# Hybrid attention and mLSTM block with gated merge and feed-forward network

A Trainium2 kernel in Tile, and a series of changes to it. Each change is traced through the code, then its result is given.

The kernel runs attention and a chunked mLSTM over 1024 tokens, merges their gated branches, and follows with a gated feed-forward network and a final norm. Several large products use a seven-product scheme: `operand` and `prep` form the block sums, `split` cuts each into a high and a low part, and `product7` accumulates three matmuls per term in PSUM. The down projection walks the seven products in `DORD`, adding their combinations into the residual rows `xo` before `finish` scales and stores them. Many SBUF tiles share the 37 slots of tag `blk`, while smaller tags such as `ev`, `hs`, `wk` and the PSUM tags `mm`, `mb` and `st` rotate over two to seven slots. Tile derives waits from the recorded reads and writes, except between two TensorE instructions on one PSUM tile, which get queue order only; that is enough except across row tiles in one bank, so beside giving each row tile its own PSUM tile what remains to the code is mainly write-before-read order and enough slots.

## The inputs

The reference program's inputs, by name, type and shape:

~~~text
x: float32 [1, 1024, 1024]
norm1_g: float32 [1, 1024]
w_in: float32 [1, 1024, 4360]
conv_w: float32 [1, 4, 512]
conv_b: float32 [1, 512]
i_bias: float32 [1, 4]
f_bias: float32 [1, 4]
mlstm_norm_g: float32 [1, 512]
attn_sinks: float32 [1, 8]
w_attn_branch: float32 [1, 512, 1024]
w_mlstm_branch: float32 [1, 512, 1024]
w_out: float32 [1, 1024, 1024]
norm2_g: float32 [1, 1024]
w_ffn_gate: float32 [1, 1024, 2816]
w_ffn_up: float32 [1, 1024, 2816]
w_ffn_down: float32 [1, 2816, 1024]
final_norm_g: float32 [1024]
~~~

## The kernel

This version passes the check below. Parts that the changes do not touch are left out, as marked.

~~~python
from contextlib import ExitStack
import numpy as np
import concourse.bass as bass
import concourse.tile as tile
from concourse import mybir
from concourse._compat import with_exitstack
F32 = mybir.dt.float32
F32R = mybir.dt.float32r
AF = mybir.ActivationFunctionType
ALU = mybir.AluOpType
PSUM = bass.MemoryType.PSUM
P = 128
S = 1024
D = 1024
FF = 2816
KD = D // P
NF = FF // P
NT = S // P
HALF = 512
EPS = 1e-6
BIG = 3.0e38
BF16 = mybir.dt.bfloat16
C_G1, C_G2, C_G3, C_GM, C_CW, C_CB, C_SINK, C_IB, C_FB, C_SEL, C_HM, C_END = 0, 8, 16, 24, 28, 44, 48, 56, 57, 58, 66, 70
@with_exitstack
def hybrid_block(ctx, tc, xT, xt, par, g3row, cst, abias, w_fm, w_mv, w_br, w_pr, w_dn, out):
    nc = tc.nc
    V, A, G, T = nc.vector, nc.scalar, nc.gpsimd, nc.tensor
    NB, NX = 37, 1032
    cp = ctx.enter_context(tc.tile_pool(name="cp", bufs=1))
    sb = ctx.enter_context(tc.tile_pool(name="sb", bufs=1))
    wp = ctx.enter_context(tc.tile_pool(name="wp", bufs=1))
    wk = ctx.enter_context(tc.tile_pool(name="wk", bufs=3))
    sm = ctx.enter_context(tc.tile_pool(name="sm", bufs=2))
    dr = ctx.enter_context(tc.tile_pool(name="dr", bufs=1, space=bass.MemoryType.DRAM))
    pm = ctx.enter_context(tc.tile_pool(name="pm", bufs=3, space=PSUM))
    ph_a = ExitStack()
    pa = ph_a.enter_context(tc.tile_pool(name="pa", bufs=2, space=PSUM))
    ph_0 = ExitStack()
    p0 = ph_0.enter_context(tc.tile_pool(name="p0", bufs=6))
    def blk(name, dtype=F32, n=1024):
        return sb.tile([P, n], dtype, name=name, tag="blk", bufs=NB)
    def work(name, dtype=F32):
        return wk.tile([P, HALF], dtype, name=name, tag="wk", bufs=3)
    def mm_ps():
        return pm.tile([P, HALF], F32, name="mm", tag="mm", bufs=3)
    def sc_ps():
        return pa.tile([P, HALF], F32, name="sc", tag="sc", bufs=2)
    def tp_ps():
        return pa.tile([P, HALF], F32, name="tp", tag="tp", bufs=2)
    def po_ps():
        return pa.tile([P, HALF], F32, name="po", tag="po", bufs=1)
    lo_eng = [V]
    def split(hi, lo, src, eng=V):
        A.activation(hi, src, AF.Copy)
        eng.tensor_tensor(lo, src, hi.bitcast(F32), ALU.subtract)
    def weights(src, nk, w=P):
        return weights_split(weights_load(src, nk * w), nk, w)
    def weights_load(src, n):
        raw = wp.tile([P, n], F32, name="wraw", tag="wraw", bufs=2)
        nc.sync.dma_start(out=raw, in_=src)
        return raw
    def weights_split(raw, nk, w=P, parts_at=None):
# ... lines 63 to 65 left out
        def part(c):
            hi = wp.tile([P, per * w], F32R, name="whi", tag="whi", bufs=5)
            lo = wp.tile([P, per * w], F32R, name="wlo", tag="wlo", bufs=5)
            split(hi, lo, raw[:, c:c + per * w], lo_eng[0])
            parts.append((hi, lo))
        for c in range(0, n, per * w):
            part(c) if parts_at is None else parts_at.append(lambda c=c: part(c))
        def at(k):
            hi, lo = parts[k // per]
            o = (k % per) * w
            return hi[:, o:o + w], lo[:, o:o + w]
        return at
    def product(ps, terms, between=None):
        n = len(terms)
        for i, (ah, al, bh, bl) in enumerate(terms):
            T.matmul(ps, ah, bh, start=(i == 0), stop=False)
            T.matmul(ps, ah, bl, start=False, stop=False)
            T.matmul(ps, al, bh, start=False, stop=(i == n - 1))
            if i == 1 and between:
                between()
    def hs(h):
        return slice(h * HALF, (h + 1) * HALF)
    def proj(wt, act, nk, h, ps=None, between=None):
        ps = mm_ps() if ps is None else ps
        product(ps, [wt(k) + act(k, h) for k in range(nk)], between)
        return ps
    def pv2(b):
        return b.rearrange("p (h t) -> p h t", h=2)
    prm = cp.tile([P, C_END], F32, name="prm")
    nc.sync.dma_start(out=prm, in_=par)
    ones = cp.tile([P, P], F32, name="ones")
    V.memset(ones, 1.0)
    nhalf = cp.tile([P, 8], F32, name="nhalf")
    V.memset(nhalf, -0.5)
    idn = cp.tile([P, P], F32, name="idn")
    msk = cp.tile([P, P], F32, name="msk")
    selr = cp.tile([64, 8], F32R, name="selr")
    nsink = cp.tile([P, 8], F32, name="nsink")
    Rt = cp.tile([P, S], F32, name="Rt")
    rstd1 = cp.tile([P, NT], F32, name="rstd1")
    def rstd_of(dst, ss, n, nt):
        V.tensor_scalar(dst[:, :nt], ss, 1.0 / n, EPS, ALU.mult, ALU.add)
        G.tensor_tensor(dst[:, :nt], dst[:, :nt], nhalf[:, :nt], ALU.pow)
    def rows_of(dst, rs, c0, ps):
        for t in range(4):
            T.matmul(ps[:, t * P:(t + 1) * P], rs[:, c0 + t:c0 + t + 1].to_broadcast([P, P]), idn, start=True, stop=True)
        A.activation(dst, ps, AF.Copy)
    ones_r = cp.tile([P, P], F32R, name="ones_r")
# ... lines 114 to 118 left out
    xrs = [p0.tile([P, S], F32, name="xr", tag="x", bufs=6) for k in range(4)]
    wr = [wp.tile([P, 1024], F32, name="wraw", tag="wraw", bufs=2) for i in range(2)]
    def load(dst, src, *halves):
        for h in halves or (None,):
            c = slice(0, 1024) if h is None else hs(h)
            nc.sync.dma_start(out=dst[:, c], in_=src[:, c])
# ... lines 125 to 136 left out
    for k in range(KD):
# ... lines 138 to 148 left out
        if k + 4 < KD:
            xr = p0.tile([P, S], F32, name="xr", tag="x", bufs=6)
# ... lines 151 to 156 left out
    ss1 = sm.tile([P, 8], F32, name="ss1", bufs=1)
    for t in range(NT):
        x_ = p0.tile([P, S], F32, name="xt", tag="x", bufs=6)
# ... lines 160 to 219 left out
    ab = sb.tile([P, 2048], BF16, name="ab", tag="blk", bufs=NB)
# ... lines 221 to 224 left out
    pA = ph_a1.enter_context(tc.tile_pool(name="pA", bufs=2))
    o = [[None, None], [None, None]]
    st_a = {}
    def attn_a(n, g):
# ... lines 229 to 232 left out
        sv = pA.tile([P, 4, 256], F32, name="s", bufs=2)
        mx = sm.tile([P, 4], F32, name="mx")
        qs = pA.tile([P, 4, P], F32R, name="qs", bufs=2)
# ... lines 236 to 251 left out
        nm = sm.tile([P, 4], F32, name="nm")
        V.scalar_tensor_tensor(nm, mx, -1.0, nsink[:, sk], ALU.mult, ALU.min)
        es = sm.tile([P, 4], F32, name="es")
        V.tensor_tensor(es, nm, nsink[:, sk], ALU.subtract)
        den = sm.tile([P, 4], F32, name="den")
# ... lines 257 to 265 left out
    def attn_b(n, g):
# ... lines 267 to 274 left out
        for kb in range(k0, 2):
# ... lines 276 to 278 left out
            hi = pA.tile([P, HALF], F32R, name="pth", bufs=3)
            lo = pA.tile([P, HALF], F32R, name="ptl", bufs=3)
# ... lines 281 to 283 left out
    def attn_c(n, g):
# ... lines 285 to 293 left out
        ot = pA.tile([64, HALF], F32, name="ot", bufs=1)
# ... lines 295 to 321 left out
    gt = cp.tile([P, 64], F32, name="gt")
# ... lines 323 to 343 left out
    def silu_qk():
        for i in range(4):
            for h in range(2):
                r = pv2(qk[i // 2][h])[:, i % 2]
                A.activation(r, r, AF.Silu, bias=prm[:, C_CB + i:C_CB + i + 1])
    def run(it, n=1):
        for _ in range(n):
            next(it, None)
    def gate(dst, wt, h, sigmoid=True):
        ps = proj(wt, u_, KD, h)
        V.tensor_tensor(dst, ps, Rt[:, hs(h)], ALU.mult)
        if sigmoid:
            A.activation(dst, dst, AF.Sigmoid)
    gad = dr.tile([KD, P, S], F32, name="gad")
    gmd = dr.tile([KD, P, S], F32, name="gmd")
    od = dr.tile([2, 2, P, S], F32, name="od")
    def ga_items():
        for j in range(KD):
            wt = weights(w_fm[10 + j], KD)
            ga = blk("ga")
            for h in range(2):
                gate(ga[:, hs(h)], wt, h, False)
                if h:
                    nc.sync.dma_start(out=gad[j], in_=ga)
                yield
# ... lines 369 to 385 left out
    nmub = cp.tile([64, HALF], F32R, name="nmub")
    nmu = cp.tile([32, P], F32, name="nmu")
    gtok = cp.tile([P, 160], F32, name="gtok")
    def gates():
# ... lines 390 to 401 left out
        gw = pA.tile([P, NX], F32, name="gw", tag="Y", bufs=2)[:, 0:1024].rearrange("p (a t) -> p a t", a=8)
# ... lines 403 to 410 left out
        row = sm.tile([1, 64], F32, name="row", bufs=1)
        V.tensor_copy(row, pc[0:1, 0:64])
        mpr = sm.tile([1, 36], F32, name="mpr", bufs=1)
# ... lines 414 to 421 left out
        mp = sm.tile([32, 1], F32, name="mp", bufs=1)
# ... lines 423 to 436 left out
        dg = sm.tile([32, 32], F32, name="dg", bufs=1)
# ... lines 438 to 444 left out
        yield
    tz, twi, tenm, tws, tdec = (gtok[:, a * 32:(a + 1) * 32] for a in range(5))
    hT = [None] * 4
    st_m, C = {}, [None]
    def hd(c, w, h):
        return pv2(qk[w][c // 4])[(h % 2) * 64:(h % 2) * 64 + 64, h // 2, (c % 4) * P:(c % 4 + 1) * P]
    def col(c, t_, h):
        return t_[:, c * 4 + h:c * 4 + h + 1]
    def slot(h):
        i = (h % 2) * 2 + h // 2
        return slice(i * P, (i + 1) * P)
    def ml_a(c):
        pw = mm_ps()
        T.matmul(pw, selr[:, c:c + 1].to_broadcast([64, P]), nmub, start=True, stop=True)
        x_ = pA.tile([P, NX], F32, name="wsw", tag="X", bufs=2)
        w_, sw = x_[:, 0:HALF], x_[:, HALF:1024]
        V.tensor_tensor(w_.rearrange("p (h t) -> p h t", h=4), pw.rearrange("p (h t) -> p h t", h=4),
                        msk.unsqueeze(1).to_broadcast([P, 4, P]), ALU.add)
        for h in range(4):
            A.activation(w_[:, slot(h)], w_[:, slot(h)], AF.Exp, bias=col(c, tz, h), scale=1.0)
        for e in range(2):
            psc = sc_ps()
            for i in range(2):
                h = 2 * i + e
                T.matmul(psc[:, i * P:(i + 1) * P], hd(c, 1, h), hd(c, 0, h), start=True, stop=True)
            es_ = slice(e * 256, e * 256 + 256)
            V.scalar_tensor_tensor(sw[:, es_], psc[:, 0:256], 0.125, w_[:, es_], ALU.mult, ALU.mult)
        kw = None
        if c < NT - 1:
            pk = mm_ps()
            for p in range(2):
                T.transpose(pk[:, p * P:(p + 1) * P], pv2(qk[1][c // 4])[:, p, (c % 4) * P:(c % 4 + 1) * P], idn)
            kw = pA.tile([P, 256], F32, name="kw", bufs=2)
            V.tensor_tensor(kw.rearrange("p (h d) -> p h d", h=4), pk[:, 0:256].rearrange("p (h d) -> p h d", h=4),
                            tws[:, c * 4:c * 4 + 4].unsqueeze(2).to_broadcast([P, 4, 64]), ALU.mult)
        st_m[c] = (sw, kw)
    def ml_b(c):
        sw, kw = st_m.pop(c)
        vc = vbv[c // 2][:, c % 2]
        y_ = pA.tile([P, NX], F32, name="num", tag="Y", bufs=2)
        num = y_[:, 0:516].rearrange("p (h v) -> p h v", h=4)
        hn = y_[:, 516:1028]
        Cc = C[0]
        if c > 0:
            for e in range(2):
                pq = tp_ps()
                pqv = pv2(pq[:, 0:258])
                for i in range(2):
                    T.matmul(pqv[:, i], hd(c, 0, 2 * i + e), Cc[e * 64:e * 64 + 64, i], start=True, stop=True)
                for i in range(2):
                    A.activation(num[:, 2 * i + e], pqv[:, i], AF.Copy, scale=col(c, twi, 2 * i + e))
        if c < NT - 1:
            Cn = pA.tile([P, 2, 129], F32, name="C", bufs=2)
            for p in range(2):
                pcc = po_ps() if p == 0 else mm_ps()
                pcv = pv2(pcc[:, 0:258])
                for i in range(2):
                    T.matmul(pcv[:, i], kw[:, p * P:(p + 1) * P], vc[:, 2 * p + i], start=True, stop=True)
                for i in range(2):
                    r = slice(i * 64, i * 64 + 64)
                    if Cc is None:
                        V.tensor_copy(Cn[r, p], pcv[r, i])
                    else:
                        V.scalar_tensor_tensor(Cn[r, p], Cc[r, p], col(c, tdec, 2 * p + i)[r], pcv[r, i], ALU.mult, ALU.add)
            C[0] = Cn
        for p in range(2):
            pn = mm_ps() if p else tp_ps()
            pnv = pv2(pn[:, 0:258])
            for i in range(2):
                T.matmul(pnv[:, i], sw[:, slot(2 * p + i)], vc[:, 2 * p + i], start=True, stop=True)
            if c == 0:
                V.tensor_copy(num[:, 2 * p:2 * p + 2], pnv)
            else:
                V.tensor_tensor(num[:, 2 * p:2 * p + 2], pnv, num[:, 2 * p:2 * p + 2], ALU.add)
        den = sm.tile([P, 4], F32, name="mden")
        V.scalar_tensor_tensor(den, num[:, :, 128], -1.0, num[:, :, 128], ALU.mult, ALU.max)
        V.tensor_tensor(den, den, tenm[:, c * 4:c * 4 + 4], ALU.max)
        V.reciprocal(den, den)
        ssq = sm.tile([P, 4], F32, name="mss")
        for h in range(4):
            A.activation(hn[:, h * P:(h + 1) * P], num[:, h, 0:128], AF.Square, scale=den[:, h:h + 1],
                         accum_out=ssq[:, h:h + 1])
        rstd_of(ssq, ssq, 128, 4)
        V.tensor_tensor(den, den, ssq, ALU.mult)
        for h in range(4):
            V.tensor_scalar(hn[:, h * P:(h + 1) * P], num[:, h, 0:128], den[:, h:h + 1], None, ALU.mult)
        st_m[c, 1] = hn
    def ml_c(c):
        hn = st_m.pop((c, 1))
        if c % 2 == 0:
            hT[c // 2] = blk("hT")
        ph = po_ps()
        for h in range(4):
            T.transpose(ph[:, h * P:(h + 1) * P], hn[:, h * P:(h + 1) * P], idn)
        A.activation(hT[c // 2].rearrange("p (h t) -> p h t", h=4)[:, :, (c % 2) * P:(c % 2 + 1) * P],
                     ph.rearrange("p (h t) -> p h t", h=4), AF.Copy)
    gates_ = gates()
    run(gates_)
    run(gai)
    attn_c(*units[15])
    for h in range(2):
        for p in range(2):
            nc.sync.dma_start(out=od[h, p], in_=o[h][p])
    ph_a1.close()
    pA = ph_a.enter_context(tc.tile_pool(name="pA2", bufs=2))
# ... lines 550 to 552 left out
    PG, PO, PF, PN = 0, 6, 10, 10 + 2 * NP2
    ORDER = (1, 6, 5, 7, 2, 3, 4)
    LA = 4
    def halves(t):
        return t if isinstance(t, list) else (t[:, 0:HALF], t[:, HALF:1024])
    def first_two(n0, *steps):
        return [(n, i) for i2 in steps for n in (n0, n0 + 1) for i in i2]
    SEQ = first_two(PG, (1,), (2,), (5,), (6, 7), (3, 4)) + [(n, i) for n in range(PG + 2, PO) for i in ORDER]
    NSG = len(SEQ)
    for a in (PO, PO + 2, PF):
        SEQ += first_two(a, (1, 5), (6, 7), (2, 3, 4))
    SEQ += [(n, i) for n in range(PF + 2, PN) for i in ORDER]
    fz = {}
    def z_of(n):
        return fz["u" if n < PO else "m" if n < PF else "f"]
    def operand(w, i, kt, R, k=1.0):
        (z11, z12), (z21, z22) = halves(R[2 * kt]), halves(R[2 * kt + 1])
        if i > 3:
            dst, a, b, op = {5: (z11, z11, z12, ALU.subtract), 6: (z11, z22, z11, ALU.add),
                             7: (z12, z12, z22, ALU.subtract), 4: (z21, z21, z11, ALU.subtract)}[i]
            (V if kt % 2 else G).tensor_tensor(dst, a, b, op)
        else:
            dst = {1: z11, 2: z21, 3: z22}[i]
        z = blk("z" + w, F32R)
        split(z[:, 0:HALF], z[:, HALF:1024], dst)
        fz[w][i, kt] = halves(z)
    fz["u"] = {(i, kt): tuple(b[:, hs(h)] for b in u[2 * kt + o_])
               for i, o_, h in ((1, 0, 0), (2, 1, 0), (3, 1, 1)) for kt in range(4)}
    fz["m"], fz["f"] = {}, {}
    U_ = {}
    def u_load(kt, late=False):
        for k in (2 * kt, 2 * kt + 1):
            scale = prm[:, C_G1 + k:C_G1 + k + 1]
            if late:
                U_[k] = [work("xz"), work("xz") if k == 2 * kt else half("xz", "hs", 3)]
                for h in range(2):
                    nc.sync.dma_start(out=U_[k][h], in_=xT[k, :, hs(h)])
                    A.activation(U_[k][h], U_[k][h], AF.Copy, scale=scale)
            else:
                U_[k] = blk("xz")
                nc.sync.dma_start(out=U_[k], in_=xT[k])
                G.tensor_scalar(U_[k], U_[k], scale, 1.0, ALU.mult, ALU.mult)
    ml_a(0)
    run(gai)
    pieces = [lambda kt=kt, i=i: operand("u", i, kt, U_) if i else u_load(kt) for kt in range(2) for i in (0, 5, 6, 7, 4)]
    for c in range(NT):
        if c + 1 < NT:
            ml_a(c + 1)
        if 2 <= c < 7:
            pieces.pop(0)()
        ml_b(c)
        run(gai)
        if c > 0:
            ml_c(c - 1)
        if 2 <= c < 7:
            pieces.pop(0)()
    ml_c(NT - 1)
    run(gai, 16)
    ph_a.close()
    lo_eng[0] = V
    pb = ctx.enter_context(tc.tile_pool(name="pb", bufs=1, space=PSUM))
    pC = ctx.enter_context(tc.tile_pool(name="pC", bufs=1))
    def half(name, tag, bufs):
        return pC.tile([P, HALF], F32, name=name, tag=tag, bufs=bufs)
    def ev_(name):
        return half(name, "ev", 7)
    n_mm = [0]
    def mm_ps():
        n_mm[0] += 1
        return bank(n_mm[0] % 2, 0)
    def st_ps():
        return pb.tile([P, HALF], F32, name="st", tag="st", bufs=2)
    def bank(s, i):
        if i == 3:
            return st_ps()
        if s == 0:
            return pm.tile([P, HALF], F32, name="mm", tag="mm", bufs=3)
        return pb.tile([P, HALF], F32, name="mb", tag="mb", bufs=3)
    raws, hl, sums = {}, {}, {}
    def load_pair(n):
        if n in raws or n >= PN:
            return
        r = [wp.tile([P, 1024], F32, name="wraw", tag="wraw", bufs=2)]
        odd = n < PO and n % 2
        r.append([half("wr2", "hs", 3), half("wr2", "hs", 3)] if odd else blk("wr2"))
        for i in range(2):
            if odd and i:
                for k in range(2):
                    nc.sync.dma_start(out=r[i][k], in_=w_pr[n, i, :, hs(k)])
            else:
                nc.sync.dma_start(out=r[i], in_=w_pr[n, i])
        raws[n] = [x for t in r for x in halves(t)]
    def prep(g):
        n, i = SEQ[g]
        if (n, i) in ((PO, 4), (PO + 1, 4)):
            load_pair(n + 2)
        elif i == 6 and n + 1 not in (PG + 1, PF + 1) and not PO <= n + 1 <= PF:
            load_pair(n + 1)
        x11, x12, x21, x22 = raws[n]
        def s_(k, a, b):
            sums[n, k] = half("s_", "ws", 4)
            G.tensor_tensor(sums[n, k], a, b, ALU.add)
        if i in (5, 6) and (n, 5) not in sums:
            s_(5, x21, x22)
        if i == 6:
            s_(6, sums[n, 5], x11)
        elif i == 7:
            s_(7, x11, x21)
        elif i == 3:
            s_(3, x12, sums[n, 6])
        src = {1: x11, 2: x12, 4: x22}
        hi = wp.tile([P, HALF], F32R, name="whi", tag="whi", bufs=5)
        lo = wp.tile([P, HALF], F32R, name="wlo", tag="wlo", bufs=5)
        split(hi, lo, src[i] if i in src else sums[n, i])
        hl[n, i] = (hi, lo)
    def three(ps, xh, xl, zh, zl, start, stop, more):
        T.matmul(ps, xh, zh, start=start, stop=False, skip_group_check=more)
        T.matmul(ps, xh, zl, start=False, stop=False, skip_group_check=more)
        T.matmul(ps, xl, zh, start=False, stop=stop, skip_group_check=more)
    def seven(ps, n, i, more=False):
        hi, lo = hl.pop((n, i))
        z = z_of(n)
        for kt in range(4):
            c = slice(kt * P, (kt + 1) * P)
            zh, zl = z[i, kt]
            three(ps, hi[:, c], lo[:, c], zh, zl, kt == 0 and not more, kt == 3, more)
    bks, evs = {}, {}
    def product7(n, i, dst, out):
        s = n % 2
        b, e = bks.setdefault(n, {}), evs.setdefault(n, {})
        k = {1: 0, 2: 0, 6: 1, 7: 2, 4: 2, 5: 3, 3: 3}[i]
        more = i in (2, 3, 4)
        if not more:
            b[k] = bank(s, k)
        seven(b[k], n, i, more)
        if i == 1:
            e["v"] = ev_("v")
            A.activation(e["v"], b[0], AF.Copy)
        elif i == 6:
            V.tensor_tensor(e["v"], b[1], e["v"], ALU.subtract)
        elif i == 5:
            e["d5"] = ev_("d5")
            A.activation(e["d5"], b[3], AF.Copy)
        elif i == 7:
            e["w"] = ev_("w")
            V.tensor_tensor(e["w"], b[2], e["v"], ALU.add)
            G.tensor_tensor(e["w"], e["w"], e["d5"], ALU.subtract)
            out(n, 3, e["w"])
        elif i == 2:
            out(n, 0, b[0])
        else:
            ij = 1 if i == 3 else 2
            c = dst(n, ij)
            V.tensor_tensor(c, b[k], e["v"], ALU.subtract if i == 3 else ALU.add)
            out(n, ij, c)
    late = []
    def out_gate(n, ij, c):
        j, h = 2 * n + ij // 2, ij % 2
        dst = c if ij else ev_("c")
        (V if ij in (0, 1) else G).tensor_tensor(dst, c, Rt[:, hs(h)], ALU.mult)
        late.append(lambda: sig_gate(dst, j, h))
    def sig_gate(dst, j, h):
        A.activation(dst, dst, AF.Sigmoid)
        if j >= 4:
            late.append(lambda: nc.sync.dma_start(out=gmd[j - 4, :, hs(h)], in_=dst))
            return
        for q in range(2):
            t = hT[h * 2 + q][:, j * 256:(j + 1) * 256]
            V.scalar_tensor_tensor(t, t, prm[:, C_GM + j:C_GM + j + 1], dst[:, q * 256:(q + 1) * 256], ALU.mult, ALU.mult)
    load_pair(PG)
    u_load(2, True)
    load_pair(PG + 1)
    prep(0)
    prep(1)
    todo_u = [lambda i=i, kt=kt: operand("u", i, kt, U_) for kt in (2, 3) for i in (5, 6, 7, 4)]
    for t in todo_u[:4]:
        t()
    prep(2)
    prep(3)
    u_load(3, True)
    todo_u = todo_u[4:]
    os_, hs_, mg, gmv, wt_y = {}, {}, {}, {}, {}
    def load_o(h, p):
        os_[h, p] = blk("o")
        nc.sync.dma_start(out=os_[h, p], in_=od[h, p])
    def split_o(h, p):
        hi, lo = blk("oh", F32R), blk("ol", F32R)
        split(hi, lo, os_[h, p])
        os_[h, p] = (pv2(hi), pv2(lo))
    def load_g(j):
        for d, src, nm in ((mg, gad, "mg"), (gmv, gmd, "gv")):
            d[j] = blk(nm)
            nc.sync.dma_start(out=d[j], in_=src[j])
    for g in range(NSG):
        n, i = SEQ[g]
        if g + LA < NSG:
            prep(g + LA)
        if g in (0, 1, 3, 8):
            todo_u.pop(0)()
        now = late[:]
        product7(n, i, lambda n, ij: ev_("c"), out_gate)
        for f_ in now:
            late.remove(f_)
            f_()
        if n == PO - 1:
            if i == 1:
                for h in range(2):
                    for p in range(2):
                        load_o(h, p)
                load_g(0)
            elif i in (5, 7, 2, 3):
                k = (5, 7, 2, 3).index(i)
                split_o(k // 2, k % 2)
                if i == 2:
                    wt_y[0] = weights(w_br[0], 4)
    while late:
        late.pop(0)()
    for h in range(2):
        for p in range(2):
            hi, lo = (pv2(blk("hh", F32R)), pv2(blk("hl", F32R)))
            hs_[h, p] = hi, lo
            for q in range(2):
                c = slice(q * 256, (q + 1) * 256)
                split(hi[:, :, c], lo[:, :, c], pv2(hT[h * 2 + q][:, p * HALF:(p + 1) * HALF]))
    o_ = lambda k, h: tuple(b[:, k % 2] for b in os_[h, k // 2])
    h_ = lambda k, h: tuple(b[:, k % 2] for b in hs_[h, k // 2])
    for j in range(KD):
        if j + 1 < KD:
            load_g(j + 1)
        wt = wt_y.get(j) or weights(w_br[j], 4)
        wy = weights(w_br[8 + j], 4)
        if j == KD - 1:
            load_pair(PO)
            load_pair(PO + 1)
            prep(NSG)
            prep(NSG + 1)
# ... lines 789 to 792 left out
        for h in range(2):
            ps = proj(wy, h_, 4, h)
            V.tensor_tensor(gmv[j][:, hs(h)], ps, gmv[j][:, hs(h)], ALU.mult)
            G.tensor_tensor(mg[j][:, hs(h)], gmv[j][:, hs(h)], mg[j][:, hs(h)], ALU.add)
        if j % 2:
            for i in (1, 5):
                operand("m", i, j // 2, mg)
    x2d = dr.tile([NT, P, D], F32, name="x2d")
    hd_ = dr.tile([7, NP2, P, HALF], F32, name="hd_")
    ss2 = cp.tile([P, NT, KD], F32, name="ss2")
    rstd2 = cp.tile([P, 8], F32, name="rstd2")
    F_, xres, later = {}, {}, []
    def to_tokens(xc, j, h):
        pt = bank(j // 2 % 2, 0)
        for t in range(4):
            T.transpose(pt[:, t * P:(t + 1) * P], xc[:, t * P:(t + 1) * P], idn)
        x_ = work("x2")
        for q in range(2):
            c = slice(q * 256, (q + 1) * 256)
            if q == 0:
                A.activation(x_[:, c], pt[:, c], AF.Copy)
            else:
                V.tensor_copy(x_[:, c], pt[:, c])
        for t in range(4):
            c = slice(t * P, (t + 1) * P)
            A.activation(pt[:, c], pt[:, c], AF.Square, accum_out=ss2[:, h * 4 + t, j:j + 1])
        nc.sync.dma_start(out=x2d[h * 4:(h + 1) * 4, :, j * P:(j + 1) * P].rearrange("t p c -> p t c"),
                          in_=x_.rearrange("p (t c) -> p t c", t=4))
    def load_res(n, ij):
        j, h = 2 * (n - PO) + ij // 2, ij % 2
        xres[n, ij] = half("xr", "hs", 3)
        nc.sync.dma_start(out=xres[n, ij], in_=xT[j, :, hs(h)])
    def out_x(n, ij, c):
        j, h = 2 * (n - PO) + ij // 2, ij % 2
        xc = c if ij else ev_("xc")
        (V if ij == 0 else G).tensor_tensor(xc, c, xres.pop((n, ij)), ALU.add)
        if j not in F_:
            F_[j] = blk("f")
        A.activation(F_[j][:, hs(h)], xc, AF.Copy, scale=prm[:, C_G2 + j:C_G2 + j + 1])
        later.append((xc, j, h))
        if len(later) > 2:
            to_tokens(*later.pop(0))
    sgs = {}
    def h_store(p, i, src):
        if i:
            nc.sync.dma_start(out=hd_[i - 1, p], in_=src)
    def h_sums(p, h):
        x11, x21, x12, x22 = (h[k] for k in range(4))
        def s_(i, a, b, op, eng):
            t = half("hs", "hs", 3)
            eng.tensor_tensor(t, a, b, op)
            h_store(p, i, t)
            return t
        s_(7, x11, x21, ALU.subtract, G)
        s1 = s_(5, x21, x22, ALU.subtract, G)
        s2 = s_(6, s1, x11, ALU.subtract, G)
        s_(3, x12, s2, ALU.add, V)
    def dst_h(n, ij):
        return sgs[n][ij] if n % 2 == 0 else ev_("c")
    def out_h(n, ij, c):
        dst = sgs[n][ij]
        if n % 2 == 0:
            (G if ij == 3 else V).tensor_tensor(dst, c, Rt[:, hs(ij % 2)], ALU.mult)
            A.activation(dst, dst, AF.Silu)
        else:
            (V if ij in (0, 2) else G).tensor_tensor(dst, c, dst, ALU.mult)
            h_store((n - PF) // 2, {0: 1, 1: None, 2: 2, 3: 4}[ij], dst)
            if ij == 2:
                h_sums((n - PF) // 2, sgs[n])
    DORD = (1, 5, 2, 3, 6, 7, 4)
    NC_ = 7 * NP2
    LD, LP = 6, 4
    draw, dop, sT, dtm = {}, {}, {}, {}
    def t_at(p):
        if (p // 2) not in sT:
            sT[p // 2] = blk("sT")
        return halves(sT[p // 2])[p % 2]
    def dload(c):
        i, p = DORD[c // NP2], c % NP2
        t = blk("ld")
        draw[c] = t
        nc.sync.dma_start(out=t[:, 0:HALF], in_=hd_[i - 1, p])
        def ld(k, j, dst=None):
            dst = ev_("lz") if dst is None else dst
            nc.sync.dma_start(out=dst, in_=w_dn[2 * p + k, :, hs(j)])
            return dst
        z = t[:, HALF:1024]
        if i in (1, 2, 3):
            ld(*{1: (0, 0), 2: (1, 0), 3: (1, 1)}[i], z)
        elif i == 5:
            dtm[c] = ld(0, 0), ld(0, 1)
        elif i == 7:
            dtm[c] = ld(1, 1), ld(0, 1)
        elif i == 6:
            dtm[c] = (ld(1, 1),)
        else:
            dtm[c] = (ld(1, 0),)
    def dprep(c):
        i, p = DORD[c // NP2], c % NP2
        t = draw.pop(c)
        z, tm = t[:, HALF:1024], dtm.pop(c, None)
        if i == 5:
            G.tensor_tensor(t_at(p), *tm, ALU.add)
            A.activation(z, t_at(p), AF.Copy)
        elif i == 6:
            G.tensor_tensor(t_at(p), tm[0], t_at(p), ALU.add)
            A.activation(z, t_at(p), AF.Copy)
        elif i == 7:
            G.tensor_tensor(z, *tm, ALU.add)
        elif i == 4:
            G.tensor_tensor(z, tm[0], t_at(p), ALU.add)
        hi, lo = blk("xzh", F32R), blk("xzl", F32R)
        split(hi, lo, t)
        dop[c] = hi, lo
    todo = [("m", i, kt, mg) for i in (6, 7, 2, 3, 4) for kt in range(4)]
    early_f = {(PO + 2, 5): [(1, 0)], (PO + 3, 1): [(1, 1)], (PO + 3, 5): [(5, 0)], (PO + 2, 6): [(5, 1)],
               (PO + 2, 7): [(6, 0)], (PO + 3, 6): [(6, 1)], (PO + 3, 7): [(7, 0), (7, 1)], (PO + 2, 2): [(1, 2), (3, 0)],
               (PO + 2, 3): [(3, 1), (5, 2)], (PO + 2, 4): [(6, 2)], (PO + 3, 2): [(1, 3), (7, 2)],
               (PO + 3, 3): [(5, 3)], (PO + 3, 4): [(6, 3), (7, 3)]}
    need = [(n + k, ij) for n in (PO, PO + 2) for k, ijs in ((0, (3,)), (1, (3,)), (0, (0, 1, 2)), (1, (0, 1, 2))) for ij in ijs]
    for _ in range(3):
        load_res(*need.pop(0))
    prep(NSG + 2)
    prep(NSG + 3)
    for g in range(NSG, len(SEQ)):
        n, i = SEQ[g]
        if g + LA < len(SEQ):
            prep(g + LA)
        if n < PF:
            if (n, i) in ((PF - 1, 7), (PF - 1, 2)):
                load_pair(PF + (i == 2))
            product7(n, i, lambda n, ij: ev_("c"), out_x)
            if i in (7, 2, 3, 4) and need:
                load_res(*need.pop(0))
            for i_, kt in early_f.get((n, i), ()):
                operand("f", i_, kt, F_)
            if (n, i) == (PF - 1, 4):
                todo = [("f", 2, kt, F_) for kt in range(4)] + [("f", 3, kt, F_) for kt in (2, 3)]
                todo += [("f", 4, kt, F_) for kt in range(4)]
        else:
            if i == 1 and n % 2 == 0:
                sgs[n] = sgs[n + 1] = [x for _ in range(2) for x in halves(blk("sg"))]
            if (n, i) == (PF, 7):
                for h in range(2):
                    rows_of(Rt[:, hs(h)], rstd2, h * 4, pm.tile([P, HALF], F32, name="mm", tag="mm", bufs=3))
            product7(n, i, dst_h, out_h)
            if later:
                to_tokens(*later.pop(0))
                if not later:
                    V.tensor_reduce(rstd2, ss2, mybir.AxisListType.X, ALU.add)
                    rstd_of(rstd2, rstd2, D, NT)
        if n == PN - 1 and i in (7, 2, 3):
            for c in {7: range(LP), 2: range(2), 3: range(2, LP)}[i]:
                (dload if i == 7 else dprep)(c)
        for _ in range(2):
            if todo:
                operand(*todo.pop(0))
    def dmm(ps, c, t, start, stop, more):
        (xh, zh), (xl, zl) = (halves(x) for x in dop[c])
        ts = slice(t * P, (t + 1) * P)
        three(ps, xh[:, ts], xl[:, ts], zh, zl, start, stop, more)
    def quarters(name):
        return [x for _ in range(2) for x in halves(blk(name))]
    for c in range(LP, LD):
        dload(c)
    g3 = blk("g3")
    nc.sync.dma_start(out=g3, in_=g3row)
    b1, b2 = None, None
    e, xo, ss3 = {}, {}, {}
    def load_x2(t):
        xo[t] = blk("xo")
        nc.sync.dma_start(out=xo[t], in_=x2d[t])
    def add_r(t, d, src):
        V.scalar_tensor_tensor(xo[t][:, hs(d)], src, rstd2[:, t:t + 1], xo[t][:, hs(d)], ALU.mult, ALU.add)
    def square(t, d):
        if t not in ss3:
            ss3[t] = sm.tile([P, 4], F32, name="ss3", bufs=4)
        A.activation(work("junk"), xo[t][:, hs(d)], AF.Square, scale=D ** -0.5, accum_out=ss3[t][:, d:d + 1])
    def finish(t):
        ss = ss3[t]
        rs = ss[:, 3:4]
        V.tensor_scalar(rs, ss[:, 0:1], ss[:, 1:2], EPS, ALU.add, ALU.add)
        G.tensor_tensor(rs, rs, nhalf[:, 0:1], ALU.pow)
        for d in range(2):
            x_ = xo[t][:, hs(d)]
            V.scalar_tensor_tensor(x_, x_, rs, g3[:, hs(d)], ALU.mult, ALU.mult)
            nc.sync.dma_start(out=out[0, t * P:(t + 1) * P, hs(d)], in_=x_)
    def evacuated(i, t, ps):
        if t == 0 and i in (1, 5, 3):
            e[i] = quarters("e")
        if i in (1, 5, 3):
            A.activation(e[i][t], ps, AF.Copy)
        elif i == 2:
            add_r(t, 0, ps)
            square(t, 0)
        elif i == 6:
            v, c12 = e[1][t], e[3][t]
            V.tensor_tensor(v, ps, v, ALU.add)
            V.tensor_tensor(c12, c12, v, ALU.subtract)
            add_r(t, 1, c12)
            square(t, 1)
            if t > 0:
                finish(t - 1)
        elif i == 7:
            w, c22 = e[1][t], e[5][t]
            V.tensor_tensor(w, ps, w, ALU.add)
            V.tensor_tensor(c22, c22, w, ALU.subtract)
            add_r(t + 4, 1, c22)
            add_r(t + 4, 0, w)
            square(t + 4, 1)
        else:
            add_r(t + 4, 0, ps)
            square(t + 4, 0)
            finish(t + 4)
    for q, i in enumerate(DORD):
        more = i in (2, 3)
        if i in (1, 6, 4):
            b1 = [bank(0, t) for t in range(4)]
        elif i in (5, 7):
            b2 = [bank(1, t) for t in range(4)]
        bs = b1 if i in (1, 2, 6, 4) else b2
        if i in (2, 7):
            if i == 7:
                finish(3)
            for t in range(4):
                load_x2(t if i == 2 else t + 4)
        tail = LP if i == 4 else 0
        for p in range(NP2):
            c = q * NP2 + p
            if c + LD < NC_:
                dload(c + LD)
            if c + LP < NC_:
                dprep(c + LP)
            if p < NP2 - tail:
                for t in range(4):
                    dmm(bs[t], c, t, p == 0 and not more, p == NP2 - 1, more)
        for t in range(4):
            for p in range(NP2 - tail, NP2):
                dmm(bs[t], q * NP2 + p, t, False, p == NP2 - 1, more)
            evacuated(i, t, bs[t])
def _layout(i):
    f = np.float32
# ... lines 1035 to 1045 left out
    par[0:32, C_IB] = np.tile(a["i_bias"][0], 8)
    par[0:32, C_FB] = np.tile(a["f_bias"][0], 8)
# ... lines 1048 to 1058 left out
    def cols(w):
        K, N = w.shape
        return np.ascontiguousarray(w.reshape(K // P, P, N // P, P).transpose(2, 1, 0, 3)).reshape(N // P, P, K)
# ... lines 1062 to 1069 left out
    w_br = np.concatenate([cols(wa), cols(a["w_mlstm_branch"][0])], axis=0)
    pairs = lambda t: cols(t).reshape(t.shape[1] // 256, 2, P, 4, 2, P).transpose(0, 1, 2, 4, 3, 5).reshape(-1, 2, P, D)
    gu = np.stack([pairs(a[k][0]) for k in ("w_ffn_gate", "w_ffn_up")], axis=1).reshape(-1, 2, P, D)
    w_pr = np.concatenate([pairs(np.concatenate([w[:, 1792:2304], w[:, 3336:4360]], axis=1)), pairs(a["w_out"][0]), gu])
    w_dn = a["w_ffn_down"][0].reshape(NF, P, D)
    return [xT, x.reshape(NT, P, D), par, np.tile(a["final_norm_g"][None, :], (P, 1)), cst, abias, w_fm, w_mv, w_br, w_pr, w_dn]
_NAMES = ["xT", "xt", "par", "g3row", "cst", "abias", "w_fm", "w_mv", "w_br", "w_pr", "w_dn"]
def kernel(**inputs):
# ... lines 1078 to 1081 left out
    for name, arr in zip(_NAMES, _layout(inputs)):
        arr = np.ascontiguousarray(arr)
        arrays[f"in_{name}_dram"] = arr
        args.append(nc.dram_tensor(f"in_{name}_dram", arr.shape, mybir.dt.from_np(arr.dtype), kind="ExternalInput").ap())
    args.append(nc.dram_tensor("out_0_dram", (1, S, D), F32, kind="ExternalOutput").ap())
# ... lines 1087 to 1091 left out
~~~

## The check

Each version is built for the chip and then run in the instruction-level simulator with its race detector on. The run must end, and the outputs must be finite and agree with the reference within bounds. A version can fail by a data race (a PSUM bank conflict among them), a semaphore race, a deadlock, NaN or inf, wrong values, a read of memory that it has not written, or a refusal by the build. The simulator fills memory that was never written with NaN and refuses most reads of bytes that still belong to an earlier tile. Tile gives a tile its slot at its first write; tiles of one tag take their slots in the order in which the code first writes them, while other ready work may be reordered; a deadlock over slots is found when the kernel is built.

## Change 1, to the kernel above

~~~diff
--- before.py
+++ after.py
@@ -859,7 +859,7 @@
             h_store((n - PF) // 2, {0: 1, 1: None, 2: 2, 3: 4}[ij], dst)
             if ij == 2:
                 h_sums((n - PF) // 2, sgs[n])
-    DORD = (1, 5, 2, 3, 6, 7, 4)
+    DORD = (1, 5, 3, 6, 7, 4, 2)
     NC_ = 7 * NP2
     LD, LP = 6, 4
     draw, dop, sT, dtm = {}, {}, {}, {}
@@ -884,8 +884,6 @@
         elif i == 7:
             dtm[c] = ld(1, 1), ld(0, 1)
         elif i == 6:
-            dtm[c] = (ld(1, 1),)
-        else:
             dtm[c] = (ld(1, 0),)
     def dprep(c):
         i, p = DORD[c // NP2], c % NP2
@@ -893,14 +891,12 @@
         z, tm = t[:, HALF:1024], dtm.pop(c, None)
         if i == 5:
             G.tensor_tensor(t_at(p), *tm, ALU.add)
-            A.activation(z, t_at(p), AF.Copy)
-        elif i == 6:
-            G.tensor_tensor(t_at(p), tm[0], t_at(p), ALU.add)
-            A.activation(z, t_at(p), AF.Copy)
         elif i == 7:
             G.tensor_tensor(z, *tm, ALU.add)
-        elif i == 4:
-            G.tensor_tensor(z, tm[0], t_at(p), ALU.add)
+        if i in (5, 6, 4):
+            A.activation(z, t_at(p), AF.Copy)
+        if i in (3, 6):
+            G.tensor_tensor(t_at(p), z if i == 3 else tm[0], t_at(p), ALU.add)
         hi, lo = blk("xzh", F32R), blk("xzl", F32R)
         split(hi, lo, t)
         dop[c] = hi, lo
@@ -978,45 +974,41 @@
             V.scalar_tensor_tensor(x_, x_, rs, g3[:, hs(d)], ALU.mult, ALU.mult)
             nc.sync.dma_start(out=out[0, t * P:(t + 1) * P, hs(d)], in_=x_)
     def evacuated(i, t, ps):
-        if t == 0 and i in (1, 5, 3):
+        if t == 0 and i in (1, 5, 3, 6):
             e[i] = quarters("e")
         if i in (1, 5, 3):
             A.activation(e[i][t], ps, AF.Copy)
-        elif i == 2:
-            add_r(t, 0, ps)
-            square(t, 0)
+            if i == 3:
+                add_r(t, 0, e[1][t])
         elif i == 6:
-            v, c12 = e[1][t], e[3][t]
-            V.tensor_tensor(v, ps, v, ALU.add)
+            v, c12 = e[6][t], e[3][t]
+            V.tensor_tensor(v, ps, e[1][t], ALU.add)
             V.tensor_tensor(c12, c12, v, ALU.subtract)
             add_r(t, 1, c12)
             square(t, 1)
-            if t > 0:
-                finish(t - 1)
         elif i == 7:
-            w, c22 = e[1][t], e[5][t]
+            w, c22 = e[6][t], e[5][t]
             V.tensor_tensor(w, ps, w, ALU.add)
             V.tensor_tensor(c22, c22, w, ALU.subtract)
             add_r(t + 4, 1, c22)
             add_r(t + 4, 0, w)
             square(t + 4, 1)
         else:
-            add_r(t + 4, 0, ps)
-            square(t + 4, 0)
-            finish(t + 4)
+            t = t + 4 if i == 4 else t
+            add_r(t, 0, ps)
+            square(t, 0)
+            finish(t)
     for q, i in enumerate(DORD):
-        more = i in (2, 3)
+        more = i == 3
         if i in (1, 6, 4):
             b1 = [bank(0, t) for t in range(4)]
-        elif i in (5, 7):
+        elif i != 3:
             b2 = [bank(1, t) for t in range(4)]
-        bs = b1 if i in (1, 2, 6, 4) else b2
-        if i in (2, 7):
-            if i == 7:
-                finish(3)
+        bs = b1 if i in (1, 6, 4) else b2
+        if i in (3, 7):
             for t in range(4):
-                load_x2(t if i == 2 else t + 4)
-        tail = LP if i == 4 else 0
+                load_x2(t if i == 3 else t + 4)
+        tail = LP if i == 2 else 0
         for p in range(NP2):
             c = q * NP2 + p
             if c + LD < NC_:
~~~

The change reorders the down-projection products in `DORD` so that product 2 comes last, and moves the running sums in `t_at`, the `e` tiles, the `load_x2` calls and the `finish` calls to match. Two things are to be checked: whether the four `ss3` slots suffice for the row tiles live between `square` and `finish`, and whether `t_at(p)` holds the right sum at each product.

`square(t, d)` makes `ss3[t]` with `bufs=4` at its first call for a row tile, and `finish(t)` is its last reader. In the new `DORD`, product 6 calls `square(t, 1)` for t = 0 to 3 and fills all four slots. `finish` for these rows now stands in the `else` branch for product 2, the last entry. Product 7 comes earlier and calls `square(t + 4, 1)`, so `ss3[4]` is a fifth tile and waits for `finish(0)`.

`finish(0)` reads column 0, which `square(0, 0)` writes under product 2. That activation also writes a `work("junk")` tile, and `wk` tiles are first written in code order. The junk of `square(4, 1)` precedes it, and its first write is the activation that waits. So `square(4, 1)` waits for `finish(0)`, that for `square(0, 0)`, and that for `square(4, 1)`.

`t_at(p)` is `ld(0, 0)` plus `ld(0, 1)` at product 5, gains `ld(1, 1)` at 3, is copied at 6, gains `ld(1, 0)` there and is copied at 4. Those sums are right, but the slots admit no schedule.

Verdict: it deadlocks.

Result: the version deadlocked.

~~~text
DeadlockException: Deadlock detected!
Tile ss3_11016 (needed by I-11018, InstActivation from kernel.py::966) is waiting for a slot of tag 'ss3' (without tag= or offset=, a tile's tag is its name) of pool 'sm' (bufs=4); all of that tag's slots are held by ss3_10750, ss3_10756, ss3_10762, ss3_10768.
If the tiles on a line above must be live at the same time, raise bufs= for their tag or give some of them another tag.
  line 1079, in kernel: with tile.TileContext(nc) as tc:
~~~

## Change 2, to the kernel above

~~~diff
--- before.py
+++ after.py
@@ -803,10 +803,10 @@
     rstd2 = cp.tile([P, 8], F32, name="rstd2")
     F_, xres, later = {}, {}, []
     def to_tokens(xc, j, h):
-        pt = bank(j // 2 % 2, 0)
+        pt = st_ps()
         for t in range(4):
             T.transpose(pt[:, t * P:(t + 1) * P], xc[:, t * P:(t + 1) * P], idn)
-        x_ = work("x2")
+        x_, junk = work("x2"), work("junk")
         for q in range(2):
             c = slice(q * 256, (q + 1) * 256)
             if q == 0:
@@ -815,7 +815,7 @@
                 V.tensor_copy(x_[:, c], pt[:, c])
         for t in range(4):
             c = slice(t * P, (t + 1) * P)
-            A.activation(pt[:, c], pt[:, c], AF.Square, accum_out=ss2[:, h * 4 + t, j:j + 1])
+            A.activation(junk[:, c], x_[:, c], AF.Square, accum_out=ss2[:, h * 4 + t, j:j + 1])
         nc.sync.dma_start(out=x2d[h * 4:(h + 1) * 4, :, j * P:(j + 1) * P].rearrange("t p c -> p t c"),
                           in_=x_.rearrange("p (t c) -> p t c", t=4))
     def load_res(n, ij):
@@ -830,7 +830,7 @@
             F_[j] = blk("f")
         A.activation(F_[j][:, hs(h)], xc, AF.Copy, scale=prm[:, C_G2 + j:C_G2 + j + 1])
         later.append((xc, j, h))
-        if len(later) > 2:
+        if len(later) > 1:
             to_tokens(*later.pop(0))
     sgs = {}
     def h_store(p, i, src):
@@ -859,7 +859,7 @@
             h_store((n - PF) // 2, {0: 1, 1: None, 2: 2, 3: 4}[ij], dst)
             if ij == 2:
                 h_sums((n - PF) // 2, sgs[n])
-    DORD = (1, 5, 2, 3, 6, 7, 4)
+    DORD = (1, 5, 3, 6, 7, 4, 2)
     NC_ = 7 * NP2
     LD, LP = 6, 4
     draw, dop, sT, dtm = {}, {}, {}, {}
@@ -884,8 +884,6 @@
         elif i == 7:
             dtm[c] = ld(1, 1), ld(0, 1)
         elif i == 6:
-            dtm[c] = (ld(1, 1),)
-        else:
             dtm[c] = (ld(1, 0),)
     def dprep(c):
         i, p = DORD[c // NP2], c % NP2
@@ -893,14 +891,12 @@
         z, tm = t[:, HALF:1024], dtm.pop(c, None)
         if i == 5:
             G.tensor_tensor(t_at(p), *tm, ALU.add)
-            A.activation(z, t_at(p), AF.Copy)
-        elif i == 6:
-            G.tensor_tensor(t_at(p), tm[0], t_at(p), ALU.add)
-            A.activation(z, t_at(p), AF.Copy)
         elif i == 7:
             G.tensor_tensor(z, *tm, ALU.add)
-        elif i == 4:
-            G.tensor_tensor(z, tm[0], t_at(p), ALU.add)
+        if i in (5, 6, 4):
+            A.activation(z, t_at(p), AF.Copy)
+        if i in (3, 6):
+            G.tensor_tensor(t_at(p), z if i == 3 else tm[0], t_at(p), ALU.add)
         hi, lo = blk("xzh", F32R), blk("xzl", F32R)
         split(hi, lo, t)
         dop[c] = hi, lo
@@ -966,7 +962,7 @@
         V.scalar_tensor_tensor(xo[t][:, hs(d)], src, rstd2[:, t:t + 1], xo[t][:, hs(d)], ALU.mult, ALU.add)
     def square(t, d):
         if t not in ss3:
-            ss3[t] = sm.tile([P, 4], F32, name="ss3", bufs=4)
+            ss3[t] = gtok[:, P + 4 * t:P + 4 * t + 4]
         A.activation(work("junk"), xo[t][:, hs(d)], AF.Square, scale=D ** -0.5, accum_out=ss3[t][:, d:d + 1])
     def finish(t):
         ss = ss3[t]
@@ -978,45 +974,41 @@
             V.scalar_tensor_tensor(x_, x_, rs, g3[:, hs(d)], ALU.mult, ALU.mult)
             nc.sync.dma_start(out=out[0, t * P:(t + 1) * P, hs(d)], in_=x_)
     def evacuated(i, t, ps):
-        if t == 0 and i in (1, 5, 3):
+        if t == 0 and i in (1, 5, 3, 6):
             e[i] = quarters("e")
         if i in (1, 5, 3):
             A.activation(e[i][t], ps, AF.Copy)
-        elif i == 2:
-            add_r(t, 0, ps)
-            square(t, 0)
+            if i == 3:
+                add_r(t, 0, e[1][t])
         elif i == 6:
-            v, c12 = e[1][t], e[3][t]
-            V.tensor_tensor(v, ps, v, ALU.add)
+            v, c12 = e[6][t], e[3][t]
+            V.tensor_tensor(v, ps, e[1][t], ALU.add)
             V.tensor_tensor(c12, c12, v, ALU.subtract)
             add_r(t, 1, c12)
             square(t, 1)
-            if t > 0:
-                finish(t - 1)
         elif i == 7:
-            w, c22 = e[1][t], e[5][t]
+            w, c22 = e[6][t], e[5][t]
             V.tensor_tensor(w, ps, w, ALU.add)
             V.tensor_tensor(c22, c22, w, ALU.subtract)
             add_r(t + 4, 1, c22)
             add_r(t + 4, 0, w)
             square(t + 4, 1)
         else:
-            add_r(t + 4, 0, ps)
-            square(t + 4, 0)
-            finish(t + 4)
+            t = t + 4 if i == 4 else t
+            add_r(t, 0, ps)
+            square(t, 0)
+            finish(t)
     for q, i in enumerate(DORD):
-        more = i in (2, 3)
+        more = i == 3
         if i in (1, 6, 4):
             b1 = [bank(0, t) for t in range(4)]
-        elif i in (5, 7):
+        elif i != 3:
             b2 = [bank(1, t) for t in range(4)]
-        bs = b1 if i in (1, 2, 6, 4) else b2
-        if i in (2, 7):
-            if i == 7:
-                finish(3)
+        bs = b1 if i in (1, 6, 4) else b2
+        if i in (3, 7):
             for t in range(4):
-                load_x2(t if i == 2 else t + 4)
-        tail = LP if i == 4 else 0
+                load_x2(t if i == 3 else t + 4)
+        tail = LP if i == 2 else 0
         for p in range(NP2):
             c = q * NP2 + p
             if c + LD < NC_:
~~~

The change puts product 2 last in `DORD`, keeps `ss3` in columns of `gtok`, and has `to_tokens` transpose into `st_ps()`, square from `x_` into `junk`, and start with fewer entries queued in `later`. Two things are to be checked: whether `to_tokens` can always get an `st` slot beside the open banks of `product7`, and whether those `gtok` columns are dead when `square` writes them.

Tag `st` has two slots. `product7` takes one at product 5 and frees it when product 3's subtraction reads `b[3]`. `first_two` runs both product 5s before either product 3, so 8 and 9 hold both slots until (8, 3). With `if len(later) > 1:` one entry is left from 6 and 7, the `c` of (7, 4), and its transposes, called at (8, 7), wait for (8, 3). At that subtraction `ev` holds this `c`, `v` and `w` of 8 and of 9, and `xc` of (8, 2): six of seven. The new `c` takes the seventh, the subtraction runs, and its `st` slot passes to the transposes, which free the old `c`. Later calls reuse that slot in turn.

`tdec` is columns 128 to 159 of `gtok`, and `ss3[t]` is four columns from `P + 4 * t`, so eight row tiles fit without overlap. `ml_b` reads `tdec` only inside the chunk loop, while `square` first runs in the `DORD` loop; Tile orders each write after those reads. `finish` reads columns 0 and 1, which `square` wrote, and writes column 3 before using it.

Verdict: it passes the check.

Result: the version passed the check.

## Change 3, on top of change 2

~~~diff
--- before.py
+++ after.py
@@ -803,10 +803,10 @@
     rstd2 = cp.tile([P, 8], F32, name="rstd2")
     F_, xres, later = {}, {}, []
     def to_tokens(xc, j, h):
-        pt = st_ps()
+        pt = bank(j // 2 % 2, 0)
         for t in range(4):
             T.transpose(pt[:, t * P:(t + 1) * P], xc[:, t * P:(t + 1) * P], idn)
-        x_, junk = work("x2"), work("junk")
+        x_ = work("x2")
         for q in range(2):
             c = slice(q * 256, (q + 1) * 256)
             if q == 0:
@@ -815,7 +815,7 @@
                 V.tensor_copy(x_[:, c], pt[:, c])
         for t in range(4):
             c = slice(t * P, (t + 1) * P)
-            A.activation(junk[:, c], x_[:, c], AF.Square, accum_out=ss2[:, h * 4 + t, j:j + 1])
+            A.activation(pt[:, c], pt[:, c], AF.Square, accum_out=ss2[:, h * 4 + t, j:j + 1])
         nc.sync.dma_start(out=x2d[h * 4:(h + 1) * 4, :, j * P:(j + 1) * P].rearrange("t p c -> p t c"),
                           in_=x_.rearrange("p (t c) -> p t c", t=4))
     def load_res(n, ij):
@@ -830,7 +830,7 @@
             F_[j] = blk("f")
         A.activation(F_[j][:, hs(h)], xc, AF.Copy, scale=prm[:, C_G2 + j:C_G2 + j + 1])
         later.append((xc, j, h))
-        if len(later) > 1:
+        if len(later) > 2:
             to_tokens(*later.pop(0))
     sgs = {}
     def h_store(p, i, src):
~~~

The change moves the transposes of `to_tokens` from `st_ps()` to `bank(j // 2 % 2, 0)`, squares `pt` in place without `junk`, and lets `later` hold one more entry. Two things are to be checked: whether the `mm` and `mb` slots suffice beside the banks `product7` keeps open, and whether the seven `ev` slots cover the tiles `later` holds along with those of `product7`.

`j` is `2 * (n - PO) + ij // 2`, so `j // 2` is `n - PO`, and `pt` lands in `mm` for n = 6 and 8 and in `mb` for 7 and 9. Each tag has three slots. `product7` keeps `b[0]` from product 1 to product 2 and `b[2]` from 7 to 4. `b[1]` is read at once at product 6 into the existing `e["v"]`, which needs no new slot. The third slot therefore alternates between `b[1]` and `pt`. `pt` is copied into one `wk` tile and squared in place, so its release depends on no later product.

Pairs 6 and 7 leave two `c` tiles in `later`. When (8, 7) first writes `w`, `ev` holds those two, `v` and `d5` of 8 and of 9, and this `w`: exactly seven. The subtraction of `d5` frees one, and the same `out_x` pops the older `c`, whose transposes can take an `mb` slot. (9, 7) frees the next two in the same way. At the `c` of (8, 3) only both `v`, both `w` and `xc` can remain, so it is the sixth.

Verdict: it passes the check.

Result: the version passed the check.

## Change 4, to the kernel above

~~~diff
--- before.py
+++ after.py
@@ -803,10 +803,10 @@
     rstd2 = cp.tile([P, 8], F32, name="rstd2")
     F_, xres, later = {}, {}, []
     def to_tokens(xc, j, h):
-        pt = bank(j // 2 % 2, 0)
+        pt = st_ps()
         for t in range(4):
             T.transpose(pt[:, t * P:(t + 1) * P], xc[:, t * P:(t + 1) * P], idn)
-        x_ = work("x2")
+        x_, junk = work("x2"), work("junk")
         for q in range(2):
             c = slice(q * 256, (q + 1) * 256)
             if q == 0:
@@ -815,7 +815,7 @@
                 V.tensor_copy(x_[:, c], pt[:, c])
         for t in range(4):
             c = slice(t * P, (t + 1) * P)
-            A.activation(pt[:, c], pt[:, c], AF.Square, accum_out=ss2[:, h * 4 + t, j:j + 1])
+            A.activation(junk[:, c], x_[:, c], AF.Square, accum_out=ss2[:, h * 4 + t, j:j + 1])
         nc.sync.dma_start(out=x2d[h * 4:(h + 1) * 4, :, j * P:(j + 1) * P].rearrange("t p c -> p t c"),
                           in_=x_.rearrange("p (t c) -> p t c", t=4))
     def load_res(n, ij):
~~~

The change makes `to_tokens` transpose into a tile from `st_ps()` and square the copied `x_` into a new `junk` work tile. Two things are to be checked: whether an `st` slot can come free for `to_tokens` while `product7` holds banks for products 5 and 3 and `later` holds `ev` tiles, and whether three `wk` slots suffice for `x_` and `junk`.

In `product7`, product 5 takes an `st` slot and holds it until product 3's subtraction reads `b[3]`. `first_two` runs both product 5s of a pair before either product 3, so 8 and 9 hold both slots. With `if len(later) > 2:`, the eight entries of 6 and 7 leave two, the `c` tiles of (7, 3) and (7, 4). (8, 7) appends its `w`, so `to_tokens` must transpose the first `c` into a third `st` tile, which waits for (8, 3).

At (8, 3) `ev` holds those two `c`, `v` and `w` of 8 and of 9, and `xc` of (8, 2): seven of seven. The subtraction writes a new `c`, an eighth. Each old `c`, `w` and `xc` is held until an `st` tile takes its transposes, and each `v` until its products 3 and 4. (9, 3) cannot go first, because its `c` follows in the tag. The subtraction needs an `ev` slot that the transposes free, and they need the `st` slot that the subtraction frees.

`x_` and `junk` use two of three `wk` slots and are freed by their own call, so `wk` closes no circle.

Verdict: it deadlocks.

Result: the version deadlocked.

~~~text
DeadlockException: Deadlock detected!
Tile st_5945 (needed by I-5946, InstMatmult from kernel.py::808) is waiting for a slot of tag 'st' (without tag= or offset=, a tile's tag is its name) of pool 'pb' (bufs=2); all of that tag's slots are held by st_5831, st_5879.
Tile wraw_6387 (needed by I-6389, InstDMACopy from kernel.py::643) is waiting for a slot of tag 'wraw' (without tag= or offset=, a tile's tag is its name) of pool 'wp' (bufs=2); all of that tag's slots are held by wraw_5991, wraw_6171.
Tile xr_6116 (needed by I-6117, InstDMACopy from kernel.py::824) is waiting for a slot of tag 'hs' of pool 'pC' (bufs=3); all of that tag's slots are held by xr_5959, xr_6028, xr_6074.
[cut]
~~~

## Change 5, to the kernel above

~~~diff
--- before.py
+++ after.py
@@ -710,11 +710,9 @@
         j, h = 2 * n + ij // 2, ij % 2
         dst = c if ij else ev_("c")
         (V if ij in (0, 1) else G).tensor_tensor(dst, c, Rt[:, hs(h)], ALU.mult)
-        late.append(lambda: sig_gate(dst, j, h))
-    def sig_gate(dst, j, h):
         A.activation(dst, dst, AF.Sigmoid)
         if j >= 4:
-            late.append(lambda: nc.sync.dma_start(out=gmd[j - 4, :, hs(h)], in_=dst))
+            nc.sync.dma_start(out=gmd[j - 4, :, hs(h)], in_=dst)
             return
         for q in range(2):
             t = hT[h * 2 + q][:, j * 256:(j + 1) * 256]
~~~

The change drops the deferral through `late`, so `out_gate` applies the sigmoid and then stores to `gmd` or multiplies into `hT` at once. Two things are to be checked: whether each `ev` tile behind `dst` stays held until its sigmoid, store or `hT` multiply has read it, and whether every part of `gmd` is stored before `load_g` reads it.

In `out_gate`, `dst` is the `ev` tile `c`, or a new `ev_("c")` when `ij` is 0. The scaling writes it, `A.activation(dst, dst, AF.Sigmoid)` rewrites it, and then a DMA to `gmd` or two `V.scalar_tensor_tensor` calls into `hT` read it. Tile releases a tile only after all its accessors, so the slot stays held through the last of them. None of these steps asks for a further slot: the sigmoid works in place, `hT` is already allocated, and `gmd` is in DRAM. Beside them `product7` keeps at most `v` and `d5` for two values of n and one current `w`, five of seven slots, so the `ev` slots keep turning over.

`j` is `2 * n + ij // 2`, so n = 2 to 5 store `gmd[0]` to `gmd[7]`, each in two halves. `load_g(0)` stands after product (5, 1), and both halves of `gmd[0]` were issued at (2, 2) and (2, 3). `load_g(1)` to `load_g(7)` stand in the merge loop, after the whole `NSG` loop. `gmd` is a tile of pool `dr`, so Tile makes each load wait for its stores. The emptied `late` leaves its loops without work.

Verdict: it passes the check.

Result: the version passed the check.

## Change 6, on top of change 5

~~~diff
--- before.py
+++ after.py
@@ -559,9 +559,8 @@
         return [(n, i) for i2 in steps for n in (n0, n0 + 1) for i in i2]
     SEQ = first_two(PG, (1,), (2,), (5,), (6, 7), (3, 4)) + [(n, i) for n in range(PG + 2, PO) for i in ORDER]
     NSG = len(SEQ)
-    for a in (PO, PO + 2, PF):
-        SEQ += first_two(a, (1, 5), (6, 7), (2, 3, 4))
-    SEQ += [(n, i) for n in range(PF + 2, PN) for i in ORDER]
+    for a, b in ((PO, PF), (PF, PN)):
+        SEQ += first_two(a, (1, 5), (6, 7), (2, 3, 4)) + [(n, i) for n in range(a + 2, b) for i in ORDER]
     fz = {}
     def z_of(n):
         return fz["u" if n < PO else "m" if n < PF else "f"]
@@ -591,21 +590,21 @@
             else:
                 U_[k] = blk("xz")
                 nc.sync.dma_start(out=U_[k], in_=xT[k])
-                G.tensor_scalar(U_[k], U_[k], scale, 1.0, ALU.mult, ALU.mult)
+                A.activation(U_[k], U_[k], AF.Copy, scale=scale)
     ml_a(0)
     run(gai)
-    pieces = [lambda kt=kt, i=i: operand("u", i, kt, U_) if i else u_load(kt) for kt in range(2) for i in (0, 5, 6, 7, 4)]
     for c in range(NT):
         if c + 1 < NT:
             ml_a(c + 1)
-        if 2 <= c < 7:
-            pieces.pop(0)()
         ml_b(c)
         run(gai)
         if c > 0:
             ml_c(c - 1)
-        if 2 <= c < 7:
-            pieces.pop(0)()
+        if c in (2, 5):
+            u_load(c // 3)
+        if c in (3, 6):
+            for i in (5, 6, 7, 4):
+                operand("u", i, c // 3 - 1, U_)
     ml_c(NT - 1)
     run(gai, 16)
     ph_a.close()
@@ -633,10 +632,9 @@
         if n in raws or n >= PN:
             return
         r = [wp.tile([P, 1024], F32, name="wraw", tag="wraw", bufs=2)]
-        odd = n < PO and n % 2
-        r.append([half("wr2", "hs", 3), half("wr2", "hs", 3)] if odd else blk("wr2"))
+        r.append([half("wr2", "hs", 3), half("wr2", "hs", 3)] if n == PG + 1 else blk("wr2"))
         for i in range(2):
-            if odd and i:
+            if n == PG + 1 and i:
                 for k in range(2):
                     nc.sync.dma_start(out=r[i][k], in_=w_pr[n, i, :, hs(k)])
             else:
@@ -644,9 +642,7 @@
         raws[n] = [x for t in r for x in halves(t)]
     def prep(g):
         n, i = SEQ[g]
-        if (n, i) in ((PO, 4), (PO + 1, 4)):
-            load_pair(n + 2)
-        elif i == 6 and n + 1 not in (PG + 1, PF + 1) and not PO <= n + 1 <= PF:
+        if i == 6 and n + 1 not in (PG + 1, PO, PO + 1, PF, PF + 1):
             load_pair(n + 1)
         x11, x12, x21, x22 = raws[n]
         def s_(k, a, b):
@@ -705,7 +701,6 @@
             c = dst(n, ij)
             V.tensor_tensor(c, b[k], e["v"], ALU.subtract if i == 3 else ALU.add)
             out(n, ij, c)
-    late = []
     def out_gate(n, ij, c):
         j, h = 2 * n + ij // 2, ij % 2
         dst = c if ij else ev_("c")
@@ -747,24 +742,18 @@
             prep(g + LA)
         if g in (0, 1, 3, 8):
             todo_u.pop(0)()
-        now = late[:]
         product7(n, i, lambda n, ij: ev_("c"), out_gate)
-        for f_ in now:
-            late.remove(f_)
-            f_()
         if n == PO - 1:
-            if i == 1:
+            if i == 7:
                 for h in range(2):
                     for p in range(2):
                         load_o(h, p)
                 load_g(0)
-            elif i in (5, 7, 2, 3):
-                k = (5, 7, 2, 3).index(i)
-                split_o(k // 2, k % 2)
+            elif i in (2, 3):
+                split_o(i - 2, 0)
+                split_o(i - 2, 1)
                 if i == 2:
                     wt_y[0] = weights(w_br[0], 4)
-    while late:
-        late.pop(0)()
     for h in range(2):
         for p in range(2):
             hi, lo = (pv2(blk("hh", F32R)), pv2(blk("hl", F32R)))
@@ -903,13 +892,9 @@
         split(hi, lo, t)
         dop[c] = hi, lo
     todo = [("m", i, kt, mg) for i in (6, 7, 2, 3, 4) for kt in range(4)]
-    early_f = {(PO + 2, 5): [(1, 0)], (PO + 3, 1): [(1, 1)], (PO + 3, 5): [(5, 0)], (PO + 2, 6): [(5, 1)],
-               (PO + 2, 7): [(6, 0)], (PO + 3, 6): [(6, 1)], (PO + 3, 7): [(7, 0), (7, 1)], (PO + 2, 2): [(1, 2), (3, 0)],
-               (PO + 2, 3): [(3, 1), (5, 2)], (PO + 2, 4): [(6, 2)], (PO + 3, 2): [(1, 3), (7, 2)],
-               (PO + 3, 3): [(5, 3)], (PO + 3, 4): [(6, 3), (7, 3)]}
-    need = [(n + k, ij) for n in (PO, PO + 2) for k, ijs in ((0, (3,)), (1, (3,)), (0, (0, 1, 2)), (1, (0, 1, 2))) for ij in ijs]
-    for _ in range(3):
-        load_res(*need.pop(0))
+    last_x = {1: [(1, 0), (1, 1)], 6: [(1, 2), (5, 0)], 5: [(5, 1), (5, 2)], 7: [(6, 0), (6, 1)],
+              2: [(1, 3), (6, 2), (7, 0)], 3: [(5, 3), (6, 3)], 4: [(7, 1), (7, 2), (7, 3)]}
+    res_at = {1: 3, 6: 0, 5: 1, 7: 2}
     prep(NSG + 2)
     prep(NSG + 3)
     for g in range(NSG, len(SEQ)):
@@ -917,16 +902,18 @@
         if g + LA < len(SEQ):
             prep(g + LA)
         if n < PF:
-            if (n, i) in ((PF - 1, 7), (PF - 1, 2)):
-                load_pair(PF + (i == 2))
+            if i in res_at:
+                load_res(n, res_at[i])
+            if n == PF - 1 and i == 6:
+                load_pair(PF)
+            if n == PF - 1 and i == 2:
+                load_pair(PF + 1)
             product7(n, i, lambda n, ij: ev_("c"), out_x)
-            if i in (7, 2, 3, 4) and need:
-                load_res(*need.pop(0))
-            for i_, kt in early_f.get((n, i), ()):
-                operand("f", i_, kt, F_)
-            if (n, i) == (PF - 1, 4):
-                todo = [("f", 2, kt, F_) for kt in range(4)] + [("f", 3, kt, F_) for kt in (2, 3)]
-                todo += [("f", 4, kt, F_) for kt in range(4)]
+            if n == PF - 1:
+                for i_, kt in last_x[i]:
+                    operand("f", i_, kt, F_)
+                if i == 4:
+                    todo = [("f", i_, kt, F_) for i_ in (2, 3, 4) for kt in range(4)]
         else:
             if i == 1 and n % 2 == 0:
                 sgs[n] = sgs[n + 1] = [x for _ in range(2) for x in halves(blk("sg"))]
@@ -936,9 +923,8 @@
             product7(n, i, dst_h, out_h)
             if later:
                 to_tokens(*later.pop(0))
-                if not later:
-                    V.tensor_reduce(rstd2, ss2, mybir.AxisListType.X, ALU.add)
-                    rstd_of(rstd2, rstd2, D, NT)
+                V.tensor_reduce(rstd2, ss2, mybir.AxisListType.X, ALU.add)
+                rstd_of(rstd2, rstd2, D, NT)
         if n == PN - 1 and i in (7, 2, 3):
             for c in {7: range(LP), 2: range(2), 3: range(2, LP)}[i]:
                 (dload if i == 7 else dprep)(c)
~~~

The change reorders `SEQ` for the output products, regroups `u_load` and `operand` calls, moves the pair, residual and `F_` operand steps, and computes `rstd2` after every `to_tokens` call in the feed-forward part. Two things are to be checked: whether three `hs` slots serve the new `load_res` order without a circular wait, and whether every element of `ss2` is written before each `V.tensor_reduce` reads it.

`hs` has three slots. For 6 and 7 the loads come in the order (6, 3), (6, 1), (7, 3), (7, 1), (6, 0), (6, 2), (7, 0), (7, 2). The fourth waits for `out_x` at (6, 7), the fifth for (7, 7), and the rest for (6, 2), (6, 3) and (6, 4). Each of these consumes a residual already loaded, so no circle forms. In 8 and 9 the fourth load likewise waits only for product 7's own output.

`ss2` has `NT` times `KD`, 64 columns, and each `to_tokens` call writes four, so all 16 entries are needed. `if len(later) > 2:` leaves two entries after (9, 4): those of (9, 3) and (9, 4). After product (10, 1) one is popped, and `V.tensor_reduce(rstd2, ss2, mybir.AxisListType.X, ALU.add)` now follows at once. The entry of (9, 4) has `j` 7 and `h` 0, so `ss2[:, 0:4, 7]` has no writer yet, and the reduction reads four columns never written.

The output would not depend on that reduction: (10, 5) writes those columns and recomputes all of `rstd2` before `rows_of` reads it at (10, 7). The simulator stops at the first reduction.

Verdict: it reads memory that it has not written, or goes out of bounds.

Result: the version read memory that it had not written, or went out of bounds.

~~~text
RuntimeError: Attempt to read data for sbuf tensor ss2_5308 (id: 726) accessed memory that's partially uninitialized
~~~
